# A change to a kernel

A Trainium2 kernel in raw Bass. Each change is traced through the code before it is run; then its result is given, and at the end why.

## The inputs

From the reference program:

~~~python
D_MODEL = 1024
BATCH = 1
SEQ = 256
DEPTH = 2
CHUNK = 64
D_MIX = D_MODEL
D_POOL = D_MIX // 2
POOL_WINDOWS = (2, 4, 8, 16)
N_POOL_GROUPS = len(POOL_WINDOWS)
POOL_GROUP = D_POOL // N_POOL_GROUPS
D_MLSTM = D_MIX - D_POOL
N_MLSTM_HEADS = 4
MLSTM_HEAD_DIM = D_MLSTM // N_MLSTM_HEADS
CONV_WIDTH = 4
D_IN = D_POOL + 4 * D_MLSTM + 2 * N_MLSTM_HEADS
D_FF_DENSE = ((8 * D_MODEL // 3 + 127) // 128) * 128
N_EXPERTS = 8
TOP_K = 2
D_FF_EXPERT = 7 * D_MODEL // 2
N_DENSE_LAYERS = (DEPTH + 1) // 2
N_MOE_LAYERS = DEPTH // 2
ALPHA = (2 * DEPTH) ** 0.25
BETA = (8 * DEPTH) ** -0.25
LN_EPS = 1e-5
kernel_name = "hybrid_pool_mlstm_moe_deepnorm"
_drawn_inputs = setup_inputs
def setup_inputs(seed: int = 0) -> dict:
    key = jax.random.key(seed)
    ks = jax.random.split(key, 24)
    f32 = jnp.float32
    H = N_MLSTM_HEADS
    nrm = lambda k, shape, scale: jax.random.normal(k, shape, f32) * scale
    x = nrm(ks[0], (BATCH, SEQ, D_MODEL), 1.0)
    w_in = nrm(ks[1], (DEPTH, D_MODEL, D_IN), D_MODEL ** -0.5)
    gate_bias0 = jnp.concatenate([jnp.zeros((H,), f32), jnp.linspace(3.0, 6.0, H, dtype=f32)])
    b_gates = gate_bias0[None, :] + nrm(ks[2], (DEPTH, 2 * H), 0.1)
    conv_w = nrm(ks[3], (DEPTH, CONV_WIDTH, 2 * D_MLSTM), CONV_WIDTH ** -0.5)
    conv_b = nrm(ks[4], (DEPTH, 2 * D_MLSTM), 0.02)
    pool_w = nrm(ks[5], (DEPTH, N_POOL_GROUPS, POOL_GROUP, POOL_GROUP), POOL_GROUP ** -0.5)
    pool_scale = 1.0 + nrm(ks[6], (DEPTH, D_POOL), 0.1)
    mlstm_g = 1.0 + nrm(ks[7], (DEPTH, D_MLSTM), 0.1)
    w_out = nrm(ks[8], (DEPTH, D_MIX, D_MODEL), BETA * D_MIX ** -0.5)
    ln1_g = 1.0 + nrm(ks[9], (DEPTH, D_MODEL), 0.05)
    ln1_b = nrm(ks[10], (DEPTH, D_MODEL), 0.02)
    ln2_g = 1.0 + nrm(ks[11], (DEPTH, D_MODEL), 0.05)
    ln2_b = nrm(ks[12], (DEPTH, D_MODEL), 0.02)
    wg_dense = nrm(ks[13], (N_DENSE_LAYERS, D_MODEL, D_FF_DENSE), D_MODEL ** -0.5)
    wu_dense = nrm(ks[14], (N_DENSE_LAYERS, D_MODEL, D_FF_DENSE), D_MODEL ** -0.5)
    wd_dense = nrm(ks[15], (N_DENSE_LAYERS, D_FF_DENSE, D_MODEL), BETA * D_FF_DENSE ** -0.5)
    w_router = nrm(ks[16], (N_MOE_LAYERS, D_MODEL, N_EXPERTS), D_MODEL ** -0.5)
    b_router = nrm(ks[17], (N_MOE_LAYERS, N_EXPERTS), 0.01)
    wg_exp = nrm(ks[18], (N_MOE_LAYERS, N_EXPERTS, D_MODEL, D_FF_EXPERT), D_MODEL ** -0.5)
    wu_exp = nrm(ks[19], (N_MOE_LAYERS, N_EXPERTS, D_MODEL, D_FF_EXPERT), D_MODEL ** -0.5)
    wd_exp = nrm(ks[20], (N_MOE_LAYERS, N_EXPERTS, D_FF_EXPERT, D_MODEL), BETA * D_FF_EXPERT ** -0.5)
    return {"x": x, "w_in": w_in, "b_gates": b_gates, "conv_w": conv_w, "conv_b": conv_b,
            "pool_w": pool_w, "pool_scale": pool_scale, "mlstm_g": mlstm_g, "w_out": w_out,
            "ln1_g": ln1_g, "ln1_b": ln1_b, "ln2_g": ln2_g, "ln2_b": ln2_b,
            "wg_dense": wg_dense, "wu_dense": wu_dense, "wd_dense": wd_dense,
            "w_router": w_router, "b_router": b_router,
            "wg_exp": wg_exp, "wu_exp": wu_exp, "wd_exp": wd_exp}
def setup_inputs(seed=0):
    import zlib
    import numpy as np
    out = dict(_drawn_inputs(seed))
    spreads = {}
    factors = {'conv_b': 8.0, 'b_router': 18.616}
    for name, (base, spread) in spreads.items():
        noise = np.random.default_rng([zlib.crc32(name.encode()), seed]).standard_normal(out[name].shape)
        drawn = base * np.exp(spread * noise) if base else spread * noise
        out[name] = __import__('jax').numpy.asarray(drawn.astype(out[name].dtype))
    for name, factor in factors.items():
        out[name] = (out[name] * factor).astype(out[name].dtype)
    return out
~~~

## The kernel

This version passes the check below. Parts that the changes do not touch are left out, as marked.

~~~python
from contextlib import ExitStack
import numpy as np
import concourse.bass as bass
from concourse import mybir
F32 = mybir.dt.float32
F32R = mybir.dt.float32r
I32 = mybir.dt.int32
ALU = mybir.AluOpType
ACT = mybir.ActivationFunctionType
AX_X = mybir.AxisListType.X
P = 128
T = 256
TT = T // P
D = 1024
DK = D // P
# ... lines 16 to 26 left out
F_EXP = 3584
# ... lines 28 to 31 left out
EXP_BLOCKS = 2
EBLK = F_EXP // EXP_BLOCKS
EHALF = EBLK // 2
ECHUNKS = EBLK // P
assert EBLK == 7 * 256
# ... lines 37 to 44 left out
PAIRS = E // 2
UNIT = 2048
RAW = 7
# ... lines 48 to 55 left out
assert DENSE_LAST == 2
GATE_UNITS = DK
DOWN_UNITS = EBLK // (2 * P)
PLAIN = 3
ITEM_UNITS = EXP_BLOCKS * (2 * GATE_UNITS + DOWN_UNITS)
# ... lines 61 to 63 left out
        out += [("g", b), ("u", b)]
        if b:
            out.append(("d", b - 1))
    return out + [("d", blocks - 1)]
DENSE_ORDER = [(k, b, h) for k, b in block_order(DENSE_BLOCKS) for h in range(2 if b < DENSE_BLOCKS - 1 else 1)]
def block_phases(p, b):
    g, d = range(GATE_UNITS), range(DOWN_UNITS)
    if (p, b) == (0, 0):
# ... lines 72 to 78 stand in the diff
AT = {u: n for n, u in enumerate(UNITS)}
WIDE_AT = [n for n, u in enumerate(UNITS) if u[2] == "A"]
N_WIDE = len(WIDE_AT)
ORDINAL = {n: o for o, n in enumerate(WIDE_AT)}
EXTRA = [(kind, b, q) for b in range(EXP_BLOCKS) for kind in "gud"
         for q in range(DOWN_UNITS if kind == "d" else GATE_UNITS)]
assert N_UNITS == 2 * PAIRS * ITEM_UNITS and N_WIDE == PAIRS * ITEM_UNITS and len(EXTRA) == ITEM_UNITS
# ... lines 86 to 94 stand in the diff
MOE_UNIT0 = 2 * MIXER_UNITS + DENSE_UNITS
def mixer_unit(l, kind, half):
    return MIXER_UNIT0[l] + MIXER_KINDS.index((kind, half))
def dense_unit(kind, b, half=0):
    return DENSE_UNIT0 + DENSE_ORDER.index((kind, b, half))
def dense_chunks(b):
    return min(4, DENSE_CHUNKS - 4 * b)
def dense_halves(b):
    return 2 if b < DENSE_BLOCKS - 1 else 1
def dense_turned_after(b):
# ... lines 105 to 111 stand in the diff
TABLE_STEPS = (0, 1, 2, 7, 9, 10, 12, 14, 18, 21)
RING = 10
ESG_SLOT, EH_SLOTS = RING, (RING + 1, RING + 2)
FIRST_SLOTS = [*range(RAW), ESG_SLOT, RAW, *EH_SLOTS, RAW + 1, RAW + 2]
LEAD = len(FIRST_SLOTS)
FIRST_LOADS = [*range(RAW), 8, 9, 10, 7, 11, 12]
assert sorted(FIRST_LOADS) == list(range(LEAD)) and LEAD <= 2 * GATE_UNITS
SLOT = [FIRST_SLOTS[n] if n < LEAD else (n - LEAD) % RING for n in range(N_UNITS)]
USE = [SLOT[:n].count(s) for n, s in enumerate(SLOT)]
def slot_before(n):
    return max(m for m in range(n) if SLOT[m] == SLOT[n])
C_ID, C_TRI, C_ONES = 0, 128, 256
C_IOTA = C_ONES + T
C_LT = C_IOTA + P
C_INV = C_LT + E * E
C_CE = C_INV + GROUPS * 16
C_RANK = C_CE + E
C_CAP = C_RANK + E
# ... lines 130 to 134 left out
class Steps:
    def __init__(self, eng, sem, base=0):
        self.eng, self.sem, self.base, self.n = eng, sem, base, 0
    def add(self, ins):
        ins.then_inc(self.sem, 1)
        self.n += 1
    def wait(self):
        self.eng.wait_ge(self.sem, self.base + self.n)
# ... lines 143 to 145 left out
def build(nc, x, w_in, b_gates, conv_w, conv_b, pool_w, pool_scale, mlstm_g, w_out, ln1_g, ln1_b, ln2_g, ln2_b,
          wg_dense, wu_dense, wd_dense, w_router, b_router, wg_exp, wu_exp, wd_exp, consts, out):
    with ExitStack() as ctx:
        def sb(name, shape, dt=F32):
            return ctx.enter_context(nc.sbuf_tensor(name, shape, dt))
        def sem(name):
            return ctx.enter_context(nc.semaphore(name))
        raw = sb("raw", [P, RAW, UNIT])
# ... lines 154 to 159 left out
        XG, EH = DK * P, EBLK
# ... lines 161 to 178 left out
        arena = sb("arena", [P, ARENA])
# ... lines 180 to 236 left out
        esg = carve([EBLK], 2048)
# ... lines 238 to 248 left out
        assert at[0] <= ARENA - UNIT, at[0]
        y_x, scat_x = arena[:, 2048 + EBLK:][:, 0:D], arena[:, 2048 + EBLK + D:][:, 0:T]
# ... lines 251 to 259 left out
        count = carve([E])
        key = carve([E])
# ... lines 262 to 274 left out
        assert at[0] <= at_ya + D
        order_int = sb("order_int", [P, MAX_ITEMS + 3], I32)
        psum = ctx.enter_context(nc.psum_tensor("bank", [P, 8, HALF], F32))
        bank = [psum[:, n, :] for n in range(8)]
        ident = cst[:, C_ID:C_ID + P]
        tri = cst[:, C_TRI:C_TRI + P]
        ones = cst[:, C_ONES:C_ONES + P]
        ones_t = cst[0:HEADS, C_ONES:C_ONES + T]
        iota = cst[:, C_IOTA:C_IOTA + P]
        eps_col = small[:, 1:2]
        landed = [sem(f"landed{n}") for n in range(RAW)]
        fetched = [sem(f"fetched{n}") for n in range(len(FIRST_SLOTS))]
        x_in = [sem(f"x_in{t}") for t in range(TT)]
        ident_in, consts_in, par_in, gatew_in, gateb_in, poolw_in, router_in, ln_in, out_done = map(sem, (
            "ident_in", "consts_in", "par_in", "gatew_in", "gateb_in", "poolw_in", "router_in", "ln_in", "out_done"))
        hi_ready, lo_ready, hi_first, lo_first = map(sem, ("hi_ready", "lo_ready", "hi_first", "lo_first"))
        unit_done, chunk_done, par_turned, turned, dturn, gates_mm, cols_mm, bcast_mm, score_mm, pooly_mm, pv_mm, ht_mm, \
            logit_mm, pos_mm, first_mm, gather_a, gather_b, eturn_a, eturn_b, scat_mm, st_mm, tail_mm = map(sem, (
                "unit_done", "chunk_done", "par_turned", "turned", "dturn", "gates_mm", "cols_mm", "bcast_mm", "score_mm",
                "pooly_mm", "pv_mm", "ht_mm", "logit_mm", "pos_mm", "first_mm", "gather_a", "gather_b", "eturn_a",
                "eturn_b", "scat_mm", "st_mm", "tail_mm"))
        xf_act, xhi_ready, gate_i, gate_e, gate_l, zqk_ready, qk_ready, u_ready, sig_ready, decay_ready, \
            guard_ready, hstd_ready, yhi_ready, std_ready, dsilu, dhi_ready, esilu, ehi_a, ehn_ready, xg_ready, xgn_first, \
            expo_ready, ysa_ready, ysb_ready, xthi_ready, scat_ready = map(sem, (
                "xf_act", "xhi_ready", "gate_i", "gate_e", "gate_l", "zqk_ready", "qk_ready", "u_ready",
                "sig_ready", "decay_ready", "guard_ready", "hstd_ready", "yhi_ready", "std_ready", "dsilu",
                "dhi_ready", "esilu", "ehi_a", "ehn_ready", "xg_ready", "xgn_first", "expo_ready", "ysa_ready",
                "ysb_ready", "xthi_ready", "scat_ready"))
        par_ready, xf_dve, xlo_ready, absf_ready, rows_ready, conv_ready, v_ready, cols_ready, arg_ready, w_ready, \
            ypool_ready, vones_ready, hvar_ready, h_ready, ym_ready, ylo_ready, var_ready, xhat_ready, dh_ready, \
            dlo_ready, logit_ready, chosen_ready, eh_ready, elo_a, xgn_ready, xgfirst_ready, xtlo_ready, \
            acc_done, out_ready, steps, count_ready, pick_a, pick_b, pickc_ready, cur_ready, work_ready, order_ready, table_ready = map(sem, (
# ... lines 307 to 310 left out
                "out_ready", "steps", "count_ready", "pick_a", "pick_b", "pickc_ready", "cur_ready", "work_ready",
                "order_ready", "table_ready"))
        small_ready, gatew_zero, gatew_ready, pool_steps, convp_ready, pool_ready, mask_ready, \
            tokens_ready = map(sem, ("small_ready", "gatew_zero", "gatew_ready", "pool_steps", "convp_ready",
                                    "pool_ready", "mask_ready", "tokens_ready"))
        sel_ready = sem("sel_ready")
        ln_last_in, mean_ready, ysa_first, ysb_first, ysx_first, ysx_ready = map(sem, (
# ... lines 318 to 320 left out
        def par_col(name, layer, k):
            if name in R_LN:
                c = R_LN[name] + DK * layer + k
            elif name == "conv_b":
                c = R_CONVB + 8 * layer + k
            elif name == "pool_scale":
                c = R_POOLS + 4 * layer + k
            elif name == "mlstm_g":
# ... lines 329 to 342 left out
        def head_sums(t, h):
            b, c = (PV_BANKS[t], h) if h < HEADS - 1 else (4, t)
            return bank[b][:, c * (DH + 1):(c + 1) * (DH + 1)]
        POOL_BANKS = (5, 2)
        GATHER_BANKS = (2, 3)
        SUM_A, SUM_B = 0, 6
        FIRST_BANKS = ((4, 6), (5, 7))
        FIRST_B_BANK = 3
        TAIL_BANKS = (2, 3, 0, 1)
        SCATTER_BANKS = (4, 5, 7, 6)
        WORK_A, FIRST_A, GATE_B, UP_B = 0, 4, 4, 6
        FILLS = EXP_BLOCKS * 4
        def wide_bank(n, width, rows=P):
            return psum[0:rows, n:n + -(-width // HALF), :].rearrange("p a b -> p (a b)")[:, 0:width]
        def rows_of(w, r0, n):
            return w[r0:r0 + n * P, :].rearrange("(k p) n -> p k n", p=P)
        def mixer_source(l, kind, half):
            if kind == "w":
# ... lines 361 to 371 left out
        def expert_source(kind, b, half, e):
            if kind == "d":
                rows = wd_exp[0, e][EBLK * b + 2 * P * half:EBLK * b + 2 * P * (half + 1), :]
                return rows.rearrange("(k p) n -> p k n", p=P) if half == PLAIN else rows.rearrange("(p j) n -> p (j n)", j=2)
            w = {"g": wg_exp, "u": wu_exp}[kind][0, e]
            return w[P * half:P * (half + 1), b * EBLK:(b + 1) * EBLK]
        def parts_of(n, width):
            return tuple(w.rearrange("p (k n) -> p k n", n=width) for w in (w_hi[:, n % HIGH, :], w_lo[:, n % SPLIT, :]))
        def chunk_event(l, kind, c):
            if c == (TT if kind == "v" else 4) - 1:
                return unit_done, mixer_unit(l, kind, 1) + 1
            before = {"v": 0, "q": 1, "k": 4, "p": 7, "o": 10}[kind]
            return chunk_done, CHUNKS0[l] + before + c + 1
        def dense_event(kind, b, t):
            if t == TT - 1:
                return unit_done, dense_unit(kind, b, dense_halves(b) - 1) + 1
# ... lines 388 to 392 left out
        def sum_event(s, t, n):
            l = (s - 1) // 2
            if (t, n) == (TT - 1, 1):
                return unit_done, DENSE_UNIT0 + DENSE_UNITS if s == 2 else mixer_unit(l, "w", 3) + 1
            return chunk_done, (CHUNKS_MIXER + CHUNKS_DENSE if s == 2 else CHUNKS0[l] + CHUNKS_MIXER) - 3 + 2 * t + n + 1
        def xf_event(s, t, n):
            return (xf_act, xf_dve)[n], 4 * (TT * s + t + 1)
        ring = [raw[:, (MOE_UNIT0 + n) % RAW, :] for n in range(RAW)] \
            + [arena[:, ARENA - UNIT:], arena[:, 0:UNIT], tokens[:].rearrange("p t d -> p (t d)")] \
            + [esg, eh_raw[:, 0, :], eh_raw[:, 1, :]]
        assert len(ring) == len(FIRST_SLOTS)
        def done(n):
            return MOE_UNIT0 + n + 1
        def in_row_order(x):
            return x.rearrange("p (q f j) -> p q j f", f=P, j=2)
        def in_rows(x):
            return x.rearrange("p (q j f) -> p q j f", f=P, j=2)
        PLAIN0, PLAIN1 = 2 * P * PLAIN, 2 * P * (PLAIN + 1)
        def wide_pieces(x, psum):
            for c0, c1 in ((0, PLAIN0), (PLAIN1, EBLK)):
                yield in_rows(x[:, c0:c1]), in_row_order(psum[:, c0:c1])
            yield x[:, PLAIN0:PLAIN1], psum[:, PLAIN0:PLAIN1]
# ... lines 415 to 420 left out
        def split_count(o):
            return MOE_UNIT0 + o + 1
        def wide_done(o):
            return done(WIDE_AT[o]) if o >= 0 else MOE_UNIT0 + o + 1
        def landing(n):
            return fetched[SLOT[n]], 16 * (USE[n] + 1)
# ... lines 427 to 430 left out
        def gathered_extra(j, n):
            return j * 2 + (4 * (PAIRS - 1) + n + 1), j * 2 + (4 * (PAIRS - 1) + n + 3)
        def done_extra(j, u):
            return j * ITEM_UNITS + (MOE_UNIT0 + N_UNITS + u + 1)
        def split_extra(j, u):
            return j * ITEM_UNITS + (MOE_UNIT0 + N_WIDE + u + 1)
        def landing_extra(j, u):
            s = u % RING
            return fetched[s], j * (16 * len(range(s, ITEM_UNITS, RING))) + 16 * (
                SLOT.count(s) + u // RING + 1)
        def width_of(kind):
            return UNIT if kind == "d" else EBLK
        def high(o):
            return w_hi[:, (MOE_UNIT0 + o) % HIGH, :]
        def low(o):
            return w_lo[:, (MOE_UNIT0 + o) % SPLIT, :]
        block = ctx.enter_context(nc.Block())
        @block.sync
        def _(sp):
            def load(n, src):
                k, c = src.shape[1], src.shape[2]
                if n >= RAW:
                    sp.wait_ge(lo_ready, n - RAW + 1)
                dst = raw[:, n % RAW, :].rearrange("p (k n) -> p k n", n=c)[:, 0:k, :]
                sp.dma_start(dst, src).then_inc(landed[n % RAW], 16)
            for n, (kind, half) in enumerate(MIXER_KINDS):
                if n < TT:
                    sp.dma_start(tokens[:, n, :], x_d[:, n, :]).then_inc(x_in[n], 16)
                load(mixer_unit(0, kind, half), mixer_source(0, kind, half))
                if n == TT - 1:
                    for l in range(LAYERS):
                        sp.dma_start(gate_raw[:, l, :, :],
                                     w_in[l, :, GATE_COL:GATE_COL + 2 * HEADS].rearrange("(k p) h -> p k h", p=P)
                                     ).then_inc(gatew_in, 16)
                if n == SPLIT - 1:
                    sp.dma_start(cst[:, C_TRI:], consts[:, C_TRI:]).then_inc(consts_in, 16)
                    for (norm, gb), w in (((1, "g"), ln1_g), ((1, "b"), ln1_b), ((2, "g"), ln2_g), ((2, "b"), ln2_b)):
                        row = R_LN[(norm, gb)]
                        sp.dma_start(par_rows[row:row + 16, :], w.rearrange("l (k p) -> (l k) p", p=P)) \
                            .then_inc(par_in, 16)
                    for row, m, w in ((R_CONVB, 16, conv_b), (R_POOLS, 8, pool_scale), (R_MG, 8, mlstm_g)):
                        sp.dma_start(par_rows[row:row + m, :], w.rearrange("l (k p) -> (l k) p", p=P)) \
                            .then_inc(par_in, 16)
                    sp.dma_start(par_rows2, conv_w.rearrange("l j (k p) -> (l j k) p", p=P)).then_inc(par_in, 16)
            for n, (kind, b, half) in enumerate(DENSE_ORDER):
# ... lines 476 to 478 left out
            def fetch(s, kind, src, landed_at):
                dst = ring[s][:, 0:width_of(kind)]
                if len(src.shape) == 3:
                    dst = dst.rearrange("p (k n) -> p k n", n=src.shape[2])
                sp.dma_start(dst, src).then_inc(landed_at[0], 16)
            def order_at(k):
                return sp.value_load(order_int[0:1, k], min_val=0, max_val=E - 1)
            experts = {(0, "A"): 0}
            for n in FIRST_LOADS + list(range(LEAD, N_UNITS)):
                p, b, stream, kind, q = UNITS[n]
                if (p, stream) not in experts:
                    if p == 0:
                        sp.wait_ge(order_ready, 1)
                    at_e = 2 * p + 2 + "AB".index(stream)
                    experts[p, stream] = order_at(slice(at_e, at_e + 1))
                if n >= LEAD:
                    if slot_before(n) in ORDINAL:
                        sp.wait_ge(lo_ready, split_count(ORDINAL[slot_before(n)]))
                    else:
                        sp.wait_ge(unit_done, done(slot_before(n)))
                elif n < RAW:
                    sp.wait_ge(lo_ready, MOE_UNIT0 + n - RAW + 1)
                elif SLOT[n] == RAW:
                    sp.wait_ge(ylo_ready, 4 * LAYERS)
                elif SLOT[n] in EH_SLOTS:
                    sp.wait_ge(unit_done, MOE_UNIT0)
                elif SLOT[n] == ESG_SLOT:
                    sp.wait_ge(tokens_ready, TT * 3)
                elif SLOT[n] == RAW + 1:
                    sp.wait_ge(logit_mm, 1)
                else:
                    sp.wait_ge(xtlo_ready, TT)
                    sp.wait_ge(work_ready, TT)
                fetch(SLOT[n], kind, expert_source(kind, b, q, experts[p, stream]), landing(n))
            sp.wait_ge(table_ready, 1)
            n_over = sp.value_load(order_int[0:1, MAX_ITEMS + 2:MAX_ITEMS + 3], min_val=0, max_val=MAX_OVER)
            with sp.If(0 < n_over):
                with sp.Fori(0, MAX_OVER) as j:
                    with sp.If(j < n_over):
                        e = order_at(bass.ds(j + (E + 2), 1))
                        for u, (kind, b, q) in enumerate(EXTRA):
                            if u < RING:
                                sp.wait_ge(unit_done, done_extra(j, -1))
                            else:
                                sp.wait_ge(lo_ready, split_extra(j, u - RING))
                            fetch(u % RING, kind, expert_source(kind, b, q, e), landing_extra(j, u))
            last_use, last_extra = max(n for n in range(N_UNITS) if SLOT[n] == 0) - N_UNITS, (ITEM_UNITS - 1) // RING * RING - ITEM_UNITS
            sp.wait_ge(unit_done, n_over * ITEM_UNITS + (done(N_UNITS) + max(last_use, last_extra)))
            for n, w in enumerate((ln2_g, ln2_b)):
                sp.dma_start(ln_last[:, n, :], w[LAYERS - 1:LAYERS, :].partition_broadcast(P)
                             .rearrange("p a d -> p (a d)")).then_inc(ln_last_in, 16)
            for q in range(4):
                t, n = divmod(q, 2)
                c = slice(n * HALF, (n + 1) * HALF)
                sp.wait_ge(out_ready, q + 1)
                sp.dma_start(out_d[:, t, c], tokens[:, t, c]).then_inc(out_done, 16)
            sp.wait_ge(out_done, 16 * 4)
# ... lines 536 to 621 left out
        def _(act):
# ... lines 623 to 625 left out
            def round_unit(s, o, kind, landed_at, free):
                act.wait_ge(*landed_at)
                act.wait_ge(unit_done, free)
                w = width_of(kind)
                a.copy(high(o)[:, 0:w], ring[s][:, 0:w]).then_inc(hi_ready, 1)
# ... lines 631 to 634 left out
            def round_hi(n):
# ... lines 636 to 638 left out
                act.wait_ge(landed[n % RAW], 16 * (n // RAW + 1))
                if n >= HIGH:
                    act.wait_ge(unit_done, n - HIGH + 1)
# ... lines 642 to 644 left out
                else:
                    a.copy(w_hi[:, n % HIGH, :], raw[:, n % RAW, :]).then_inc(hi_ready, 1)
# ... lines 647 to 749 left out
            def dense():
# ... lines 751 to 756 left out
                def hidden_hi(b, t):
                    n = dense_chunks(b)
                    act.wait_ge(dturn, TT * b + t + 1)
                    if b >= 2:
                        act.wait_ge(unit_done, dense_unit("d", b - 2, 1) + 1)
# ... lines 762 to 813 left out
            def take_b():
                act.wait_ge(gather_b, 1)
                a.copy(xg_n.rearrange("p k c -> p (k c)"), bank[FIRST_B_BANK]).then_inc(xgn_first, 1)
            def gate_silu(pieces):
                *most, last = pieces
                for to, psum in most:
                    a.activation(to, psum, ACT.Silu)
                a.activation(*last, ACT.Silu).then_inc(esilu, 1)
            def hidden_high(i):
                for n in range(4):
                    js = slice(4 * n, min(4 * n + 4, ECHUNKS))
                    act.wait_ge(eturn_a, 4 * i + n + 1)
                    a.copy(eh_hi[:, js, :].rearrange("p j c -> p (j c)"), bank[WORK_A + n][:, 0:(js.stop - js.start) * P]) \
                        .then_inc(ehi_a, 1)
            def hidden_narrow(i):
                act.wait_ge(eturn_b, i + 1)
                a.copy(eh_n.rearrange("p (h c) t -> p h c t", h=2),
                       wide_bank(GATE_B, EHALF).rearrange("p (c h t) -> p h c t", h=2, t=NARROW)).then_inc(ehn_ready, 1)
            def experts():
                for n, (p, b, stream, kind, q) in enumerate(UNITS):
                    i, step = EXP_BLOCKS * p + b, (stream, kind, q)
                    last = p == PAIRS - 1
                    if n and n + HI_AHEAD < N_UNITS:
                        round_expert(n + HI_AHEAD)
                    if step == ("A", "g", GATE_UNITS - 1):
                        act.wait_ge(unit_done, done(n))
                        if i:
                            act.wait_ge(eturn_a, 4 * i)
                        gate_silu(wide_pieces(esg, wide_bank(WORK_A if i else FIRST_A, EBLK)))
                    if step == ("B", "g", GATE_UNITS - 1):
                        act.wait_ge(unit_done, done(n))
                        if i:
                            act.wait_ge(eturn_b, i)
                        gate_silu(narrow_pieces(esg_n, wide_bank(GATE_B, EHALF)))
                    if step == turned_a_after(p, b):
                        hidden_high(i)
# ... lines 850 to 853 left out
                    if b == 0 and step == ("A", "d", DOWN_UNITS - 1):
                        act.wait_ge(unit_done, done(n))
                        a.copy(y_a, wide_bank(SUM_A, D)).then_inc(ysa_first, 1)
                    if b == 0 and step == ("B", "d", DOWN_UNITS - 1):
                        act.wait_ge(unit_done, done(n))
                        a.copy(y_b, bank[SUM_B]).then_inc(ysb_first, 1)
                    if b == 0 and step == STEP_SLOTS:
# ... lines 861 to 864 left out
                    if b == EXP_BLOCKS - 1 and step in GATHER and not last:
                        take_both(p + 1, GATHER[step])
            def extra(j):
                i = j + PAIRS
                for n in range(2):
                    take_extra(j, n)
                def round_extra(u):
                    round_unit(u % RING, u, EXTRA[u][0], landing_extra(j, u), done_extra(j, u - HIGH if u >= HIGH else -1))
                for u in range(HI_AHEAD):
                    round_extra(u)
                for u, (kind, b, q) in enumerate(EXTRA):
                    if u + HI_AHEAD < ITEM_UNITS:
                        round_extra(u + HI_AHEAD)
                    if kind == "g" and q == GATE_UNITS - 1:
                        act.wait_ge(unit_done, done_extra(j, u))
                        act.wait_ge(eturn_a, j * FILLS + (PAIRS * FILLS + 4 * b))
                        if b == 0:
                            act.wait_ge(scat_mm, 4 * j + 4 * (PAIRS - 1))
                        gate_silu(wide_pieces(esg, wide_bank(WORK_A, EBLK)))
                    if kind == "u" and q == GATE_UNITS - 1:
                        for n in range(4):
                            js = slice(4 * n, min(4 * n + 4, ECHUNKS))
                            act.wait_ge(eturn_a, j * FILLS + (PAIRS * FILLS + 4 * b + n + 1))
                            a.copy(eh_hi[:, js, :].rearrange("p j c -> p (j c)"),
                                   bank[WORK_A + n][:, 0:(js.stop - js.start) * P]).then_inc(ehi_a, 1)
                    if kind == "d" and b == 0 and q == DOWN_UNITS - 1:
                        act.wait_ge(unit_done, done_extra(j, u))
                        a.copy(y_x, wide_bank(SUM_A, D)).then_inc(ysx_first, 1)
# ... lines 893 to 914 left out
        def _(dve):
# ... lines 916 to 918 left out
            def subtract_unit(s, o, kind, rounded, free):
                dve.wait_ge(hi_ready, rounded)
                dve.wait_ge(unit_done, free)
                w = width_of(kind)
                v.tensor_tensor(low(o)[:, 0:w], ring[s][:, 0:w], high(o)[:, 0:w].bitcast(F32), ALU.subtract) \
                    .then_inc(lo_ready, 1)
# ... lines 925 to 928 left out
            def subtract_lo(n):
# ... lines 930 to 932 left out
                if n == 0:
# ... lines 934 to 937 left out
                    v.tensor_tensor(w_lo[:, 0, UNIT // 2:], raw[:, 0, UNIT // 2:],
                                    w_hi[:, 0, UNIT // 2:].bitcast(F32), ALU.subtract).then_inc(lo_ready, 1)
                    return
                dve.wait_ge(hi_ready, n + 1)
                if n >= SPLIT:
                    dve.wait_ge(unit_done, n - SPLIT + 1)
                v.tensor_tensor(w_lo[:, n % SPLIT, :], raw[:, n % RAW, :], w_hi[:, n % HIGH, :].bitcast(F32),
                                ALU.subtract).then_inc(lo_ready, 1)
# ... lines 946 to 1247 left out
            def item_order():
                dve.wait_ge(pos_mm, 2)
                v.tensor_copy(count, bank[1][:, 0:E]).then_inc(count_ready, 1)
                dve.wait_ge(count_ready, 1)
# ... lines 1252 to 1346 left out
            def experts():
                for n, (p, b, stream, kind, q) in enumerate(UNITS):
# ... lines 1349 to 1353 left out
                    if step == ("A", "u", GATE_UNITS - 1):
                        dve.wait_ge(unit_done, done(n))
                        dve.wait_ge(esilu, 2 * i + 1)
                        hidden(wide_pieces(esg, wide_bank(WORK_A, EBLK)))
                    if step == ("B", "u", GATE_UNITS - 1):
                        dve.wait_ge(unit_done, done(n))
                        dve.wait_ge(esilu, 2 * i + 2)
# ... lines 1361 to 1363 left out
                    if b == EXP_BLOCKS - 1 and step == ("A", "d", DOWN_UNITS - 1):
                        dve.wait_ge(unit_done, done(n))
                        dve.wait_ge(ysa_first, p + 1)
                        v.tensor_tensor(y_a, y_a, wide_bank(SUM_A, D), ALU.add).then_inc(ysa_ready, 1)
                    if b == EXP_BLOCKS - 1 and step == ("B", "d", DOWN_UNITS - 1):
                        dve.wait_ge(unit_done, done(n))
# ... lines 1370 to 1380 left out
            def extra(j):
# ... lines 1382 to 1389 left out
                for u, (kind, b, q) in enumerate(EXTRA):
                    if u + AHEAD < ITEM_UNITS:
                        subtract_extra(u + AHEAD)
                    if kind == "u" and q == GATE_UNITS - 1:
                        dve.wait_ge(unit_done, done_extra(j, u))
                        dve.wait_ge(esilu, j * EXP_BLOCKS + (E * EXP_BLOCKS + b + 1))
                        hidden(wide_pieces(esg, wide_bank(WORK_A, EBLK)))
                        hidden_low(j * FILLS + (PAIRS * FILLS + 4 * b))
                dve.wait_ge(unit_done, done_extra(j, ITEM_UNITS - 1))
                dve.wait_ge(ysx_first, j + 1)
                v.tensor_tensor(y_x, y_x, wide_bank(SUM_A, D), ALU.add).then_inc(ysx_ready, 1)
# ... lines 1401 to 1442 left out
        def _(pe):
            mm = nc.tensor.matmul
            tr = nc.tensor.transpose
            def arrived(n):
                pe.wait_ge(lo_ready, n + 1)
# ... lines 1448 to 1474 left out
            def mixer(l):
                def chunks(kind, half, free=None, cs=range(4)):
# ... lines 1477 to 1479 left out
                    for c in cs:
# ... lines 1481 to 1486 left out
                        if c == 3:
                            last.then_inc(unit_done, 1)
# ... lines 1489 to 1500 left out
                def values(t, halves_):
                    for half in halves_:
# ... lines 1503 to 1515 left out
                        if t == TT - 1:
                            last.then_inc(unit_done, 1)
# ... lines 1518 to 1578 left out
                def project(q, t):
                    w = parts_of(mixer_unit(l, "w", q), D)
                    for half in range(2):
# ... lines 1582 to 1586 left out
                        if (t, half) == (TT - 1, 1):
                            last.then_inc(unit_done, 1)
# ... lines 1589 to 1614 left out
            def dense():
                def gate_up(kind, b, half, t):
# ... lines 1617 to 1632 left out
                    if t == TT - 1:
                        last.then_inc(unit_done, 1)
# ... lines 1635 to 1642 left out
                def down(b, half, t):
# ... lines 1644 to 1647 left out
                    for n in range(2):
# ... lines 1649 to 1654 left out
                        if (t, n) == (TT - 1, 1):
                            last.then_inc(unit_done, 1)
# ... lines 1657 to 1726 left out
            def gather_extra(j, n):
                if n == 0:
                    pe.wait_ge(pick_a, 2 * j + (2 * PAIRS + 2))
# ... lines 1730 to 1752 left out
            def unit_wide(o, split, kind, q, at_bank):
                pe.wait_ge(lo_ready, split)
                hi, lo = (w[:, 0:width_of(kind)] for w in (high(o), low(o)))
                if kind == "d":
                    for hw in range(2):
                        for jj in range(2):
                            j = 2 * q + jj
                            r = (slice(None), slice(jj * D + hw * HALF, jj * D + (hw + 1) * HALF))
                            last = product(bank[SUM_A + hw], (eh_hi[:, j, :], eh_lo[:, j, :]), (hi[r], lo[r]),
                                           j == 0, j == ECHUNKS - 1)
                else:
                    for n in range(4):
                        c0, c1 = n * HALF, min((n + 1) * HALF, EBLK)
                        r = (slice(None), slice(c0, c1))
                        last = product(bank[at_bank + n][:, 0:c1 - c0], (xg_hi[:, q, :], xg_lo[:, q, :]), (hi[r], lo[r]),
                                       q == 0, q == DK - 1)
                last.then_inc(unit_done, 1)
            def unit_narrow(n, kind, q):
                pe.wait_ge(*landing(n))
                w = ring[SLOT[n]]
# ... lines 1773 to 1779 left out
                else:
                    for piece in range(2):
                        c0, c1 = piece * HALF, min((piece + 1) * HALF, EHALF)
                        for h in range(2):
                            last = mm(bank[(GATE_B if kind == "g" else UP_B) + piece][h * NARROW:(h + 1) * NARROW, 0:c1 - c0],
                                      xg_n[:, q, :], w[:, h * EHALF + c0:h * EHALF + c1], start=q == 0, stop=q == DK - 1)
                last.then_inc(unit_done, 1)
            def turn_a():
                for n in range(4):
                    for j in range(4 * n, min(4 * n + 4, ECHUNKS)):
                        last = tr(bank[WORK_A + n][:, (j % 4) * P:(j % 4 + 1) * P], esg[:, j * P:(j + 1) * P], ident)
                    last.then_inc(eturn_a, 1)
            def turn_b():
                for c in range(EHALF // P):
                    last = tr(bank[GATE_B + c // 4][:, c % 4 * P:(c % 4 + 1) * P], esg_n[:, c * P:(c + 1) * P], ident)
                last.then_inc(eturn_b, 1)
            def start_phase(p, b, stream, kind):
                i = EXP_BLOCKS * p + b
                if (stream, kind) == ("A", "g"):
                    if i == 0:
                        pe.wait_ge(xg_ready, 2)
                        pe.wait_ge(xgfirst_ready, 2)
                    elif b == 0:
                        pe.wait_ge(xg_ready, gathered(p, 3)[1])
                        pe.wait_ge(xgn_ready, taken_narrow(p, 3))
                        pe.wait_ge(ysa_ready, p)
                    else:
                        pe.wait_ge(scat_ready, p + 1)
                        pe.wait_ge(ysa_first, p + 1)
                elif (stream, kind) == ("A", "u"):
                    if i == 0:
                        pe.wait_ge(xgn_first, 1)
                        pe.wait_ge(count_ready, 1)
                    else:
                        pe.wait_ge(esilu, 2 * i + 1)
                elif (stream, kind) == ("B", "g"):
                    if i == 0:
                        pe.wait_ge(esilu, 1)
                    else:
                        pe.wait_ge(ehn_ready, i)
                    if b == 0 and p:
                        pe.wait_ge(acc_done, 4 * p)
                elif (stream, kind) == ("B", "u"):
                    if i:
                        pe.wait_ge(eh_ready, 2 * i)
                    if b:
                        pe.wait_ge(ysb_first, p + 1)
                elif stream == "A":
# ... lines 1828 to 1830 left out
            def experts():
                for n, (p, b, stream, kind, q) in enumerate(UNITS[:-4]):
                    i, step = EXP_BLOCKS * p + b, (stream, kind, q)
                    last = p == PAIRS - 1
                    if q == 0:
                        start_phase(p, b, stream, kind)
                    if stream == "A":
                        unit_wide(ORDINAL[n], split_count(ORDINAL[n]), kind, q, WORK_A if i or kind == "u" else FIRST_A)
                    else:
                        unit_narrow(n, kind, q)
                    if step == turned_a_after(p, b):
                        pe.wait_ge(eh_ready, 2 * i + 1)
                        turn_a()
                    if (p, b) == (PAIRS - 1, EXP_BLOCKS - 1) and step == ("B", "u", GATE_UNITS - 1):
                        pe.wait_ge(acc_done, 4 * (PAIRS - 1))
                        pe.wait_ge(ysa_ready, PAIRS)
# ... lines 1847 to 1862 left out
                    if b == 0 and step == STEP_SLOTS:
                        pe.wait_ge(pickc_ready, 2 * TT * p + 2 * TT)
                        for m, picks in enumerate((pickc, pickc_n)):
# ... lines 1866 to 1869 left out
                    if b == EXP_BLOCKS - 1 and step in GATHER and not last:
                        gather_pair(p + 1, GATHER[step])
                    if (p, b) == (PAIRS - 1, EXP_BLOCKS - 1):
                        if step == ("B", "u", GATE_UNITS - 1):
                            scatter_tokens(3)
                            scatter_wide(0, bank[TAIL_BANKS[0]], start=False)
                        elif step == ("B", "d", 2):
                            for at_q in range(1, 4):
                                scatter_wide(at_q, bank[TAIL_BANKS[at_q]], start=False)
            def last_units():
                for n in range(N_UNITS - 4, N_UNITS):
                    unit_narrow(n, *UNITS[n][3:])
            def extra(j):
# ... lines 1883 to 1886 left out
                for u, (kind, b, q) in enumerate(EXTRA):
                    if q == 0 and kind == "g":
                        pe.wait_ge(elo_a, j * FILLS + (PAIRS * FILLS + 4 * b))
                        if b:
                            pe.wait_ge(ysx_first, j + 1)
                    elif q == 0 and kind == "u":
                        pe.wait_ge(esilu, j * EXP_BLOCKS + (E * EXP_BLOCKS + b + 1))
                    elif q == 0:
                        pe.wait_ge(eh_ready, j * EXP_BLOCKS + (E * EXP_BLOCKS + b + 1))
                        turn_a()
                        pe.wait_ge(elo_a, j * FILLS + (PAIRS * FILLS + 4 * b + 4))
                    unit_wide(u, split_extra(j, u), kind, q, WORK_A)
                pe.wait_ge(pickc_ready, TT * j + (2 * TT * PAIRS + TT))
# ... lines 1900 to 1908 left out
                pe.wait_ge(acc_done, 4 * j + 4 * PAIRS)
# ... lines 1910 to 1920 left out
            pe.wait_ge(ysb_ready, PAIRS)
# ... lines 1922 to 1968 left out
~~~

## The check

Each version is built for the chip and then run in the instruction-level simulator with its race detector on. The run must end, and the outputs must be finite and agree with the reference within bounds. A version can fail by a data race, a semaphore race, a deadlock, NaN or inf, wrong values, a read of memory that it has not written, or a refusal by the build. The simulator fills memory that was never written with NaN and refuses most reads of bytes that still belong to an earlier tile.

## Change 1, to the kernel above

~~~diff
--- before.py
+++ after.py
@@ -72,7 +72,8 @@
         return [("A", "g", g), ("A", "u", g), ("B", "g", g), ("B", "u", g), ("A", "d", d), ("B", "d", d)]
     if (p, b) == (PAIRS - 1, EXP_BLOCKS - 1):
         return [("A", "g", g), ("B", "g", g[:3]), ("A", "u", g), ("B", "g", g[3:]), ("A", "d", d), ("B", "u", g), ("B", "d", d)]
-    return [("A", "g", g), ("B", "g", g), ("A", "u", g), ("B", "u", g), ("A", "d", d), ("B", "d", d)]
+    return [("A", "g", g), ("B", "g", g[:3]), ("A", "u", g), ("B", "g", g[3:]), ("A", "d", d[:4]), ("B", "u", g),
+            ("A", "d", d[4:]), ("B", "d", d)]
 UNITS = [(p, b, stream, kind, q) for p in range(PAIRS) for b in range(EXP_BLOCKS)
          for stream, kind, qs in block_phases(p, b) for q in qs]
 N_UNITS = len(UNITS)
@@ -86,9 +87,9 @@
 def turned_a_after(p, b):
     if (p, b) == (0, 0):
         return "B", "g", 2
-    return ("B", "g", 5) if (p, b) == (PAIRS - 1, EXP_BLOCKS - 1) else ("B", "u", 2)
+    return "B", "g", 5
 def turned_b_after(p, b):
-    return ("B", "u", GATE_UNITS - 1) if (p, b) == (PAIRS - 1, EXP_BLOCKS - 1) else ("A", "d", 1)
+    return ("B", "u", GATE_UNITS - 1) if (p, b) == (PAIRS - 1, EXP_BLOCKS - 1) else ("A", "d", 1 if (p, b) == (0, 0) else 5)
 DENSE_UNITS = len(DENSE_ORDER)
 MIXER_UNIT0 = [0, MIXER_UNITS + DENSE_UNITS]
 DENSE_UNIT0 = MIXER_UNITS
@@ -105,7 +106,7 @@
     return ("d", b - 1, 0) if b else ("g", 1, 0)
 SCATTER = {("A", "g", 3): (0, 1), ("A", "g", 5): (2, 3)}
 ADD = {("A", "g", 5): (0, 1), ("A", "g", 7): (2, 3)}
-STEP_CUR, STEP_SLOTS_A, STEP_SLOTS_B, STEP_SLOTS = ("B", "u", 4), ("A", "d", 0), ("A", "d", 1), ("A", "d", 3)
+STEP_CUR, STEP_SLOTS_A, STEP_SLOTS_B, STEP_SLOTS = ("B", "g", 7), ("A", "d", 0), ("A", "d", 1), ("A", "d", 3)
 STEP_PICK_A, STEP_PICK_B = ("A", "d", 4), ("A", "d", 5)
 GATHER = {("A", "d", q + 2): q for q in range(4)}
 GATHER_B_FIRST = 5
~~~

### Trace

1. The hunks in order.
 - `block_phases`: every block except (0,0) and the last splits `B g` into 3+5 and `A d` into 4+3, with the 8 `B u` units between `("A","d",3)` and `("A","d",4)`. This touches banks 0-7, the ring order, `unit_done`, and reads of `xg_n`.
 - `turned_a_after`: becomes `("B","g",5)` for middle blocks (banks 0-3, `eturn_a`).
 - `turned_b_after`: becomes `("A","d",5)` for middle blocks (banks 4-5, `eturn_b`).
 - `STEP_CUR`: moves from `("B","u",4)` to `("B","g",7)`.
 - `GATHER`, `SCATTER` and `STEP_SLOTS*` keep their names for their steps.

2. Unit list. Middle counts are 8+3+8+5+4+8+3+7 = 46, equal to 8+8+8+8+7+7. The asserts on `N_UNITS` and `N_WIDE` hold. `AT`, `ORDINAL`, `SLOT` and `landing` are recomputed from `UNITS`, so load and consumer use one order. Every q=0 still comes first in its phase, so `start_phase` runs once per phase.

3. Stream A. For i=1, `A g` fills banks 0-3, the silu gives `esilu` 2i+1 = 3, and `A u` waits `pe.wait_ge(esilu, 2 * i + 1)`. DVE forms hidden at `("A","u",7)`. `turn_a` at `("B","g",5)` waits `eh_ready` 3, so banks 0-3 have been read before it. Does `hidden_high` overwrite `eh_hi` too early? It waits `eturn_a`, and the matmuls of the preceding `A d` were issued before those turns. The Trainium skill says matmuls start and complete in program order, so that closes. The elo wait before `A d` is in left-out lines.

4. Stream B turn. `B u` ends before `("A","d",4)`, so hidden B (`esilu` 2i+2) precedes the turn at `("A","d",5)`. Banks 4-5 hold the gate, read by the silu into `esg_n`. That silu waits `eturn_b` i, the earlier block's turn. `B d` follows unit 6, after the turn. Bank 6 serves `UP_B` and `SUM_B`; `pe.wait_ge(ysb_first, p + 1)` guards `B u` at b=1. The order of the two silus, A then B, is kept.

5. `STEP_CUR` at `("B","g",7)` exists in every block and comes before `("A","d",0)`. Its body is left out; nothing printed is broken by the move.

6. Which matmul operand must outlive the moved phase? `unit_narrow` reads `xg_n[:, q, :]` for q=0..7 in `B g` and `B u`. The index has no pair or parity, and `take_b` fills the same `xg_n` from one bank: one buffer of 8 x 64 columns.

7. Who rewrites it? At b=1 with p < PAIRS-1, `if b == EXP_BLOCKS - 1 and step in GATHER and not last: gather_pair(p + 1, GATHER[step])`, and ScalarE runs `take_both(p + 1, GATHER[step])` on the same steps. `GATHER` maps `A d` 2,3,4,5 to n=0,1,2,3. The next `A g` waits `xgn_ready` at `taken_narrow(p, 3)`, so the narrow tokens of pair p+1 are taken by this series of gathers as well.

8. By hand for p=0, b=1, earlier order: `B u` 0..7, then `A d` 0..2, gather 0. A take waiting for the gather's matmul then comes after every `B u` read, by PE order.

9. New order: `A d` 0,1,2, gather 0; `A d` 3, gather 1; `B u` 0..7; `A d` 4, gather 2; `A d` 5, gather 3. Gathers 0 and 1 belong to the next pair and are issued before `B u` reads the present pair's `xg_n`. Their takes become ready while `B u` is still ahead. p=1 and p=2 repeat this; the last pair has no gather.

10. Does a printed wait hold the two apart? For `("B","u")` PE waits `eh_ready` 2i and `ysb_first` p+1; `unit_narrow` waits only `landing(n)`. None names `xgn_ready`. The bodies of `gather_pair` and `take_both` are left out. If the take waits only for its gather, its write to `xg_n` and the `B u` reads are unordered. If the take instead waited for `B u`, gathers 0 and 1 would use both banks of `GATHER_BANKS` and a stall would depend on unseen waits. Either way the earlier ordering by PE issue is lost.

11. Wide tokens: `xg_hi` and `xg_lo` are read by `A g` and `A u`, both before `A d`, so gathers 0 and 1 do not harm them. Only the narrow operand is exposed.

12. Weighing. The expected first failure is the overwrite of `xg_n` by the next pair's narrow tokens against the moved `B u` matmuls, which the race detector should report before output values are compared. Wrong values would be the consequence, and a hang is possible only through unseen waits.

Verdict before the run: it fails with a data race (chance of passing: 10 in 100).

### Result

The version failed with a data race.

~~~text
RaceCondition: Single-core race (core 0)
WRITE(arena) without proper synchronization with prior op READ(arena) which is PE instruction #2949, but this WRITE is only synchronized with PE instructions through #2939.
Prior Instruction I-9498 :  PE Matmult out=[dt.float32@bank_set+265216:[[4096, 64], [1, 512]]] in=[dt.float32@raw_set+2944:[[14336, 128], [1, 512]], dt.float32@arena_set+4864:[[9429, 128], [1, 64]]] start_tensor_calc=False stop_tensor_calc=False tile_size=(128, 64) tile_position=(0, 64) 
Current Instruction I-2995 : ACT TensorCopy out=[dt.float32@arena_set+4864:[[9429, 128], [1, 128]]] in=[dt.float32@bank_set+1152:[[4096, 128], [192, 2], [1, 64]]]  update:S[xg_ready]++1
~~~

## Trying a fix

Steps 7 to 10 found it. The PE read is `B u` unit 0 of `unit_narrow`: 265216 = 64*4096 + 3072 is partition 64 of bank 6 (`UP_B`), and raw 2944 = 2048 + 896 is `h * EHALF`. The ACT write takes bank 2 of `GATHER_BANKS` into the same `xg_n` columns at arena 4864. `B u` must precede gather 0.

~~~diff
--- before.py
+++ after.py
@@ -73,6 +73,6 @@
     if (p, b) == (PAIRS - 1, EXP_BLOCKS - 1):
         return [("A", "g", g), ("B", "g", g[:3]), ("A", "u", g), ("B", "g", g[3:]), ("A", "d", d), ("B", "u", g), ("B", "d", d)]
-    return [("A", "g", g), ("B", "g", g[:3]), ("A", "u", g), ("B", "g", g[3:]), ("A", "d", d[:4]), ("B", "u", g),
-            ("A", "d", d[4:]), ("B", "d", d)]
+    return [("A", "g", g), ("B", "g", g[:3]), ("A", "u", g), ("B", "g", g[3:]), ("A", "d", d[:2]), ("B", "u", g),
+            ("A", "d", d[2:]), ("B", "d", d)]
 UNITS = [(p, b, stream, kind, q) for p in range(PAIRS) for b in range(EXP_BLOCKS)
          for stream, kind, qs in block_phases(p, b) for q in qs]
@@ -90,5 +90,5 @@
     return "B", "g", 5
 def turned_b_after(p, b):
-    return ("B", "u", GATE_UNITS - 1) if (p, b) == (PAIRS - 1, EXP_BLOCKS - 1) else ("A", "d", 1 if (p, b) == (0, 0) else 5)
+    return ("B", "u", GATE_UNITS - 1) if (p, b) == (PAIRS - 1, EXP_BLOCKS - 1) else ("A", "d", 1 if (p, b) == (0, 0) else 3)
 DENSE_UNITS = len(DENSE_ORDER)
 MIXER_UNIT0 = [0, MIXER_UNITS + DENSE_UNITS]
~~~

With `A d` cut after two units, every `GATHER` step follows all eight `B u` units, so a take that waits for its gather also follows their reads of `xg_n`. The middle count stays 46. The turn of stream B moves to `("A", "d", 3)`, still two units after `B u` and no later than `STEP_SLOTS`. The moved `STEP_CUR` and the slot steps ahead of `B u` rest on left-out waits and banks, where a second fault may lie. Chance of passing: 66 in 100.

The patched version passed the check.

The run confirms that order cures the race (not run on a chip). "`B u` unit 0" is false: the message has `start_tensor_calc=False` against `start=q == 0`. "`B u` must precede gather 0" overstates: it is the take's write to `xg_n` that must follow the `B u` reads. The patch gives up two of the four down units placed before `B u`; moving the turn to `("A", "d", 3)` was not proven alone.

## Why change 1 failed

A write into a buffer that has one copy must be ordered after the last read of the old data. The code sets this rule: `xg_n` has no index for the pair, and `GATHER` ties the next pair's takes to the down steps. Before the change, the phase list, with the take's wait for its gather, kept the two apart. All eight B-up units were issued before the first gather, and a take that waits for its gather's matmul is then ordered after those reads, since the Trainium skill's TensorE page says that matmuls complete in program order. The patched version restores that order. The engines are independent in the skill's overview, so a chip could multiply by the next pair's tokens; not run.

The trace in hindsight. Step 9 decided it, with steps 6 and 10, and these hold. The unit count of step 2 and the wait values of step 3 hold too.

Steps 7 and 10 rested on the left-out bodies of `gather_pair` and `take_both`. The message settles the doubt: the take is not ordered after the B-up read. It also shows that the copy into `xg_n` itself increments `xg_ready`. The possible stall in step 10 did not come first.

The unit can be narrowed down. A B-up unit issues four matmuls, two pieces by two halves, and the read is the second of its unit. If the units start right after #2939, #2949 is the tenth matmul, so q = 2, and the write is likely the take of gather 1. The patched version passed, so no second fault showed once the order was restored.

To carry over. When a phase is moved past steps that trigger a prefetch for the next item, check every single-buffered operand that the moved phase still reads against the prefetch's writer, and look for what orders the write after those reads: a wait that names them, or a wait on work that the reading engine issues and completes after them.
